# A change to a kernel

A Trainium2 kernel in raw Bass. Each change is traced through the code before it is run; then its result is given, and at the end why.

## The inputs

From the reference program:

~~~python
D_MODEL = 1024
BATCH = 1
SEQ = 256
DEPTH = 2
SSD_EXPAND = 2
SSD_INNER = SSD_EXPAND * D_MODEL
SSD_HEAD_DIM = 64
SSD_HEADS = SSD_INNER // SSD_HEAD_DIM
SSD_GROUPS = 4
SSD_STATE = 128
SSD_CONV = 5
SSD_CHUNK = 128
SSD_CONV_CH = SSD_INNER + 2 * SSD_GROUPS * SSD_STATE
DIFF_HEAD_DIM = 64
DIFF_HEADS = D_MODEL // (2 * DIFF_HEAD_DIM)
DIFF_WIDTH = DIFF_HEADS * 2 * DIFF_HEAD_DIM
Q_BLOCK = 128
ROPE_THETA = 10000.0
MEM_TOKENS = 256
CROSS_HEADS = 4
CROSS_HEAD_DIM = D_MODEL // CROSS_HEADS
CROSS_WIDTH = CROSS_HEADS * CROSS_HEAD_DIM
N_BRANCH = 3
IN_COLS = (SSD_INNER + SSD_CONV_CH + 2 * SSD_HEADS + 4 * DIFF_WIDTH
           + 2 * CROSS_WIDTH + N_BRANCH * D_MODEL)
DEEPNORM_ALPHA = (2 * DEPTH) ** 0.25
DEEPNORM_BETA = (8 * DEPTH) ** -0.25
NORM_EPS = 1e-5
N_META = 16
CONV_GROUPS = 8
CONV_GROUP_DIM = 64
D_CONV = CONV_GROUPS * CONV_GROUP_DIM
CONV_WIDTH = 3
MLA_HEADS = 8
QK_NOPE = 64
QK_ROPE = 32
V_HEAD = 64
Q_LORA = 256
KV_LORA = 128
NEG_INF = -1e30
def setup_inputs(seed=0):
    out = dict(first_inputs(seed))
    for name, value in second_inputs(seed + 1).items():
        if name != "x":
            out[name + "_2"] = value
    return out
def setup_inputs(seed=0):
    import zlib
    import numpy as np
    out = dict(_drawn_inputs(seed))
    spreads = {}
    factors = {'mem': 6.403,
     'conv_b': 8.0,
     'd_skip': 8.0,
     'ssd_norm_w': 8.0,
     'diff_lam': 8.0,
     'diff_norm_w': 8.0,
     'w_mem_kv': 6.037,
     'w_br_cross': 6.103,
     'gate_b': 8.0,
     'ln_g': 3.697,
     'ln_b': 3.611,
     'mix_b_gate_2': 8.0,
     'q_norm_g_2': 8.0,
     'kv_norm_g_2': 8.0}
    for name, (base, spread) in spreads.items():
        noise = np.random.default_rng([zlib.crc32(name.encode()), seed]).standard_normal(out[name].shape)
        drawn = base * np.exp(spread * noise) if base else spread * noise
        out[name] = __import__('jax').numpy.asarray(drawn.astype(out[name].dtype))
    for name, factor in factors.items():
        out[name] = (out[name] * factor).astype(out[name].dtype)
    return out
~~~

## The kernel

This version passes the check below. Parts that the changes do not touch are left out, as marked.

~~~python
import math
from contextlib import ExitStack
import concourse.bass as bass
from concourse import mybir
import numpy as np
F32 = mybir.dt.float32
F32R = mybir.dt.float32r
I32 = mybir.dt.int32
ACT = mybir.ActivationFunctionType
ALU = mybir.AluOpType
AXX = mybir.AxisListType.X
ds = bass.ds
P = 128
D = 1024
KT = D // P
DEPTH = 2
SEQ = 256
META = 16
TOK2 = META + SEQ
TOK_TILES = [(0, 128), (128, 128), (256, 16)]
SSD_INNER, SSD_HEADS, GROUPS, HEADS_PER_GROUP = 2048, 32, 4, 8
Z0, X0 = 0, SSD_INNER
B0 = X0 + SSD_INNER
C0 = B0 + GROUPS * P
DT0 = C0 + GROUPS * P
# ... lines 26 to 30 left out
CONV_TAPS, CONV_TILES = 5, 24
# ... lines 32 to 40 left out
MLA_HEADS, NOPE, ROPE, VH = 8, 64, 32, 64
# ... lines 42 to 45 left out
PB_CONVB, PB_NORM, PB_GATE, PB_LNG, PB_LNB, PB_DNW = 0, 24, 40, 64, 72, 80
PB_ROWS = 81
PA_ROWS = CONV_TAPS * CONV_TILES
PC_LNG, PC_LNB, PC_GATE, PC_CONV, PC_QN, PC_KVN = 0, 24, 48, 64, 76, 78
PC_ROWS = 79
K_ID = 0
# ... lines 52 to 58 left out
K_CAUS = K_SIN2 + TOK2
K_CAUS2 = K_CAUS + 3 * P
K_INV = K_CAUS2 + TOK2
K_EPS = K_INV + 1
K_SIGN = K_EPS + 3
K_SUB = K_SIGN + 1
K_COLS = K_SUB + P
EARLY_LOADS, LATE_LOADS = 7, 13
RAW = 2
PARTS = 4
# ... lines 69 to 75 stand in the diff
A_H, B_H, C_H, D_H = 0, 32, 64, 76
BASE2_Q, BASE2_H = DEPTH * L1_Q, SETUP_H + DEPTH * L1_H
L2_Q, L2_H = 46, 92
# ... lines 79 to 81 left out
SCRATCH = 10368
# ... lines 83 to 92 left out
TWO_PI = 2 * math.pi
C1 = 6.28125
C2 = float(np.float32(np.round((TWO_PI - C1) * 2 ** 20) / 2 ** 20))
C3 = TWO_PI - C1 - C2
MAGIC = 12582912.0
PI_DOWN = 3.1415925
def constants():
# ... lines 100 to 119 left out
    ang = (np.arange(TOK2, dtype=np.float32)[None, :] * inv2[:, None]).astype(np.float32)
    c[:QD, K_COS2:K_COS2 + TOK2] = 1.0
    for h in range(2):
        at = NOPE + h * (ROPE // 2)
# ... lines 124 to 132 left out
def build(nc, a):
    ctx = ExitStack()
    with ctx:
        def sb(name, shape, dt=F32):
            return ctx.enter_context(nc.sbuf_tensor(name, shape, dt))
        def sem(name):
            return ctx.enter_context(nc.semaphore(name))
        def overlaid(name, shape):
            at = -(-nc.sbuf_base // 32) * 32
# ... lines 142 to 145 left out
        const = sb("const", [P, K_COLS])
# ... lines 147 to 149 left out
        mem_hi = sb("mem_hi", [P, KT, SEQ], F32R)
        mem_lo = sb("mem_lo", [P, KT, SEQ], F32R)
        gates, gates_r = overlaid("gates", [P, 6144])
# ... lines 153 to 159 left out
        w_dt = sb("w_dt", [P, DEPTH, KT, 2 * SSD_HEADS])
        w_dt_hi = sb("w_dt_hi", [P, DEPTH, KT, 2 * SSD_HEADS], F32R)
        w_dt_lo = sb("w_dt_lo", [P, DEPTH, KT, 2 * SSD_HEADS], F32R)
        dt_bias = sb("dt_bias_b", [P, DEPTH, 64])
        neg_a = sb("neg_a", [P, DEPTH, 64])
        skip_all = sb("skip_all", [P, DEPTH, SSD_HEADS])
        skip = sb("skip", [P, DEPTH, 16])
        cosT = sb("cosT", [P, SEQ])
        sinT = sb("sinT", [P, SEQ])
# ... lines 169 to 178 left out
        ps = [ctx.enter_context(nc.psum_tensor(f"ps{i}", [P, 512], F32)) for i in range(8)]
        def view(buf, at, n, w):
            return buf[:, at:at + n * w].rearrange("p (n w) -> p n w", w=w)
        ident = const[:, K_ID:K_ID + P]
# ... lines 183 to 209 left out
        class Cut:
            def __init__(self, at=0):
                self.at = at
            def __call__(self, n, w):
                v = view(scratch, self.at, n, w)
                self.at += n * w
                assert self.at <= SCRATCH
# ... lines 217 to 224 stand in the diff
        lam_in = view(gates, 3328, DEPTH, 256)
# ... lines 226 to 232 stand in the diff
        xbc = cut(6, SEQ)
        xbc_t = cut(2, SEQ)
        z_t, z_silu = cut(2, SEQ), cut(4, SEQ)
        x_dt = cut(4, 512)
        cb = cut(1, 768)[:, 0, :]
        y_tmp = cut(1, SEQ)[:, 0, :]
        decay = view(big, 4096, 4, 768)
        dt_x = view(big, 4096, 8, 128)
        cut = Cut()
# ... lines 242 to 250 left out
        cut = Cut(8192)
        part = cut(6, SEQ)
        m_sum = cut(2, SEQ)
        cut = Cut()
        part2, m_sum2 = cut(4, TOK2), cut(2, TOK2)
        cut = Cut()
# ... lines 257 to 260 left out
        cut = Cut()
# ... lines 262 to 266 left out
        s_m, s_m2 = cut(2, 3 * P), cut(2, TOK2)
        p_h, p_h2, pT = view(scratch, 0, 2, 3 * P), view(scratch, 4 * TOK2, 2, TOK2), view(scratch, 8 * TOK2, 2, 432)
        out_tok = view(big, 0, 2, D)
        ident_in = sem("ident_in")
        x_in = [sem(f"x_half_in{h}") for h in range(2)]
        mem_in = [sem(f"mem_half_in{h}") for h in range(2)]
        pos_in = sem("positions_in")
# ... lines 274 to 280 stand in the diff
        lo_ready = sem("weights_lo_ready")
        gd = sem("tile_done")
        gf = [sem(f"bank_free{i}") for i in range(2)]
        out_done = sem("out_done")
        params_in = sem("params_in")
        names = ("idle_ready skip_ready mem_turned mem_ready x_turned xT_ready rows_turned rows_free late_turned late_free dt_hi_ready dt_lo_ready x_hi_ready mem_hi_ready rope_ready x_ready dt_done dt_pre dt_exp a_ready row_done row_hi row_ready cum_ready sel_ready rows_cleared first_tap conv_acc "
# ... lines 287 to 295 left out
        S = {n: sem(n) for n in names.split()}
# ... lines 297 to 305 left out
        def _(sp):
            def const_cols(c, n, s):
                sp.dma_start(const[:, c:c + n], a["constants"][:, c:c + n]).then_inc(s, 16)
            def load(s, dst, src):
                sp.dma_start(dst, src).then_inc(s, 16)
# ... lines 311 to 339 stand in the diff
                    load(late_rows_in, rows_c[at:at + n, :, :], src.rearrange("l b (t p) -> (b t) l p", p=P))
                for at, src in ((PC_QN, a["q_norm_g_2"]), (PC_KVN, a["kv_norm_g_2"])):
                    n = src.shape[1] // P
                    load(late_rows_in, rows_c[at:at + n, :, :], src.rearrange("l (t p) -> t l p", p=P))
                load(late_rows_in, meta_tok[0:META, 0, :], a["meta_tokens_2"])
            def unit(Q, u, l, *pieces):
                slot = slot_of(Q, 2 * u)
                moves = [(raw_at(slot)[:, k0:k0 + nk, c0:c0 + n], wcols(name, l, wk, nk, c, n)) for k0, nk, c0, n, name, wk, c in pieces]
                if turning(Q, 2 * u):
                    sp.wait_ge(lo_ready, 2 * RAW_FREED[2 * Q + u] + LO_CREDIT)
                else:
                    sp.wait_ge(lo_ready, 4 * Q + 2 * u + (LO_CREDIT - 2))
                for dst, src in moves:
                    sp.dma_start(dst, src).then_inc(wr[slot], 16)
# ... lines 354 to 356 left out
            def halves(Q, u, l, name, c, c2):
                unit(Q, u, l, (0, KT, 0, P, name, 0, c), (0, KT, P, P, name, 0, c2))
            for l in range(DEPTH):
                L = l * L1_Q
# ... lines 361 to 379 stand in the diff
                    Q = L + i * 4 + B_Q
                    for u, (name, c) in enumerate((("w_in", DQ0), ("w_in", DK0), ("w_in", DV0), ("w_in", CQ0),
                                                   ("w_mem_kv", 0), ("w_mem_kv", D), ("w_in", DG0), ("w_in", CG0))):
                        cols(Q, u, l, name, c + i * 256)
                with sp.Fori(0, 4) as i:
# ... lines 385 to 398 left out
            with sp.Fori(0, DEPTH) as l:
# ... lines 400 to 405 left out
                with sp.Fori(0, 4) as i:
# ... lines 407 to 409 left out
                    sp.wait_ge(gd, l * (2 * L2_H) + i * 10 + (2 * (BASE2_H + M3_H) - 4))
# ... lines 411 to 414 left out
                    sp.dma_start(w_ukv, wcols("w_ukv_2", l, 0, 1, i * 256, 256)).then_inc(S["mla_weights"], 16)
# ... lines 416 to 422 left out
            sp.wait_ge(S["out_copied_act"], 1)
            sp.dma_start(a["out"][0, 0:P, 0:512], out_tok[:, 0, 0:512]).then_inc(out_done, 16)
            sp.wait_ge(S["out_copied_dve"], 1)
            sp.dma_start(a["out"][0, P:2 * P, 0:512], out_tok[:, 1, 0:512]).then_inc(out_done, 16)
            sp.wait_ge(S["out_copied_act"], 2)
            sp.dma_start(a["out"][0, 0:P, 512:D], out_tok[:, 0, 512:D]).then_inc(out_done, 16)
            sp.wait_ge(S["out_copied_dve"], 2)
            sp.dma_start(a["out"][0, P:2 * P, 512:D], out_tok[:, 1, 512:D]).then_inc(out_done, 16)
            sp.wait_ge(out_done, 64)
        @block.gpsimd
        def _(pool):
            def add_bias(NL, n):
                pool.wait_ge(S["bias_ready"], NL + 1)
                pool.wait_ge(S["x_ready"], NL * KT + KT + KT)
                for o in range(KT):
                    x = xT[:, o, TOK2 - n:TOK2]
# ... lines 439 to 444 stand in the diff
                    pool.drain()
                    pool.tensor_copy(skip[h * 64:(h + 1) * 64, l, :],
                                     skip_all[h * 64:(h + 1) * 64, l, :].rearrange("p (t h) -> p h t", h=2)[:, h, :])
# ... lines 448 to 464 left out
        def _(pe):
# ... lines 466 to 493 left out
            mem = (mem_hi, mem_lo)
# ... lines 495 to 512 left out
            def mean_tiles(NL, n):
                pe.wait_ge(S["x_summed"], NL + 1)
                mm(ps[2][:, 0:n], const[:, K_SUB:K_SUB + P], x_sum[:, 0, 0:n], start=True, stop=True).then_inc(S["mean_done"], 1)
# ... lines 516 to 540 left out
            def idle_products(out, count):
                for j in range(count):
                    mm(out[:, 0:SEQ], idle[:, 0:P], idle, start=True, stop=True)
            def turn_tokens(tok, banks, arrived, turned):
                for b in range(4):
                    if b % 2 == 0:
                        pe.wait_ge(arrived[b // 2], 16)
                    for f in range(2 * b, 2 * b + 2):
                        for t in range(2):
                            m = pe.transpose(banks[b][:, (f % 2) * SEQ + t * P:(f % 2) * SEQ + (t + 1) * P],
# ... lines 551 to 564 stand in the diff
                for rows_x, n in ((rows_a, PA_ROWS), (rows_b, PB_ROWS)):
                    for l in range(DEPTH):
                        m = pe.transpose(ps[5][:, at:at + n], rows_x[0:n, l, :], const[0:n, K_ID:K_ID + n])
                        at += n
                m.then_inc(S["rows_turned"], 1)
            def turn_late():
                pe.wait_ge(late_rows_in, 16 * 7)
# ... lines 572 to 577 left out
            def first_tile():
# ... lines 579 to 584 left out
                    pe.wait_ge(S["x_ready"], j + 1)
                    m = mm(ps[0][:, 0:SEQ], w_hi[:, 0, j, :], x1[1][:, j, :], start=False, stop=(j == KT - 1))
                m.then_inc(gd, 1)
# ... lines 588 to 599 stand in the diff
                        for j in range(KT):
                            xh, xl = [x[:, j, META + t * P:META + (t + 1) * P] for x in (x_hi, x_lo)]
                            wh, wl = [w[:, ds(l, 1), j, :].rearrange("p a c -> p (a c)") for w in (w_dt_hi, w_dt_lo)]
                            mm(out, xh, wh, start=(j == 0), stop=False)
                            mm(out, xh, wl, start=False, stop=False)
                            m = mm(out, xl, wh, start=False, stop=(j == KT - 1))
                        m.then_inc(S["dt_done"], 1)
# ... lines 607 to 620 left out
                for g in range(GROUPS):
                    Q, T, G = L + g * 4 + A_Q, LH + g * 8 + A_H, l * GROUPS + g
                    if g == 0:
                        if l == 0:
# ... lines 625 to 635 stand in the diff
                    if l == g == 0:
                        pe.wait_ge(S["late_free"], 1)
                    pe.wait_ge(S["conv_ready"], G * 6 + 4)
                    for t in range(2):
                        for j in range(4):
                            m = pe.transpose(ps[4 + 3 * t][:, j * P:(j + 1) * P], xbc[:, j, t * P:(t + 1) * P], ident)
# ... lines 642 to 644 left out
                        m = mm(ps[6][:, t * SEQ:(t + 1) * SEQ], xbc[:, 4, t * P:(t + 1) * P], xbc[:, 5, :], start=True, stop=True)
                    m.then_inc(S["cb_done"], 1)
# ... lines 647 to 652 stand in the diff
                        pe.wait_ge(S["rows_cleared"], l + 1)
                    def spread_rows(j):
# ... lines 655 to 785 left out
                def project_out(Q, T, NL, x, n, merged, other_bank=0, heads=2):
                    pe.wait_ge(S["merged_ready"], merged + 3)
# ... lines 788 to 794 left out
                    pe.wait_ge(S["merged_ready"], merged + 4)
# ... lines 796 to 918 left out
        def _(act):
            def fn(out, in_, f, **kw):
                return act.activation(out, in_, f, **kw)
            def copy(out, in_, scale=1.0):
                return act.activation(out, in_, ACT.Copy, scale=scale)
# ... lines 924 to 926 left out
            def split(Q, p):
# ... lines 928 to 933 left out
                copy(w_hi[:, p % PARTS, :, :], raw_at(slot)[:, :, (p % 2) * P:(p % 2 + 1) * P]).then_inc(hi_ready, 1)
# ... lines 935 to 939 left out
            def first_squares(NL, b_col, params, n):
                copy(norm_bias[:, :], params[:, ds(b_col, KT)]).then_inc(S["bias_ready"], 1)
                c = slice(TOK2 - n, TOK2)
                for h in range(2):
                    act.wait_ge(S["centred"], NL * 2 + h + 1)
                    t = slice(2 * h, 2 * h + 2)
                    fn(squares[:, t, 0:n], xT[:, t, c], ACT.Square).then_inc(S["sq_ready"], 1)
            def square(T, o, n):
                act.wait_ge(gf[o % 2], T + o // 2 + 2)
                fn(squares[:, o, 0:n], xT[:, o, TOK2 - n:TOK2], ACT.Square).then_inc(S["sq_ready"], 1)
            def layer_norm(NL, eps, n, last_split, final=False):
                c = slice(TOK2 - n, TOK2)
                act.wait_ge(S["off_done"], NL + 1)
                fn(off2[:, 0:n], ps[4][:, 0:n], ACT.Square).then_inc(S["off_squared"], 1)
                act.wait_ge(S["var_ready"], NL + 1)
                fn(rstd_in[:, 0:n], rstd[:, 0:n], ACT.Sqrt, bias=const[:, K_EPS + eps:K_EPS + eps + 1]).then_inc(S["rstd_ready"], 1)
# ... lines 956 to 958 left out
                for o in range(KT):
                    act.wait_ge(S["ln_scaled"], NL * KT + o + 1)
                    fn(x_hi[:, o, c], xT[:, o, c], ACT.Identity, bias=norm_bias[:, o:o + 1]).then_inc(S["x_hi_ready"], 1)
# ... lines 962 to 973 stand in the diff
            for b in range(4):
                x_first(b)
# ... lines 976 to 978 left out
            at = 0
            for dst, pieces in ((pa_all, ((0, PA_ROWS, 0.5),)),
                                (pb_all, ((PB_CONVB, PB_NORM, 0.5), (PB_NORM, PB_GATE, 1.0), (PB_GATE, PB_LNG, 0.5), (PB_LNG, PB_ROWS, 1.0)))):
                n = dst.shape[2]
                for lo, hi, s in pieces:
# ... lines 984 to 992 stand in the diff
                fn(neg_a[:, :, :], neg_a[:, :, :], ACT.Exp).then_inc(S["nega_exp"], 1)
                copy(head_sel[2 * SSD_HEADS:P, :], const[2 * SSD_HEADS:P, K_ID:K_ID + SSD_HEADS])
                for r in (0, SSD_HEADS):
                    m = copy(head_sel[r:r + SSD_HEADS, :], const[r:r + SSD_HEADS, K_ID + r:K_ID + r + SSD_HEADS])
                m.then_inc(S["sel_ready"], 1)
                act.wait_ge(S["lam_dot"], 1)
                fn(stats[:, 4:8], stats[:, 0:4], ACT.Exp).then_inc(S["lam_exp"], 1)
            def x_copy(b):
                act.wait_ge(S["x_ready"], KT)
                copy(xT[:, 2 * b:2 * b + 2, META:TOK2], pair(x_banks[b])).then_inc(S["xT_ready"], 1)
            def late_copies():
                act.wait_ge(S["late_turned"], 1)
                for lo, hi, s in ((0, PC_GATE, 1.0), (PC_GATE, PC_CONV, 0.5), (PC_CONV, PC_ROWS, 1.0)):
                    copy(pc_all[:, :, lo:hi], ps[4][:, 0:DEPTH * PC_ROWS].rearrange("p (l n) -> p l n", l=DEPTH)[:, :, lo:hi], s)
                meta = ps[4][:, SEQ:SEQ + KT * META].rearrange("p (f s) -> p f s", f=KT)
                copy(xT[:, :, 0:META], meta)
# ... lines 1009 to 1015 stand in the diff
                for g in range(GROUPS):
                    Q, T, G = L + g * 4 + A_Q, LH + g * 8 + A_H, l * GROUPS + g
                    def conv_tanh(j):
                        act.wait_ge(S["conv_acc"], G * 6 + j + 1)
# ... lines 1020 to 1026 stand in the diff
                        done(T, j)
                        bank = {2: ps[6], 3: ps[5]}.get(j, ps[j % 2]) if g == 0 else ps[j % 2]
                        copy(conv_in[:, j, 2:2 + SEQ], bank[:, 0:SEQ]).then_inc(gf[j % 2], 1)
                        act.drain()
                        first = g * 4 + j if j < 4 else g + 16 + 4 * (j - 4)
# ... lines 1032 to 1037 stand in the diff
                            if j == 1:
                                small_params()
                            if j in (2, 3):
# ... lines 1041 to 1047 stand in the diff
                        done(T, 6 + j)
                        copy(z_silu[:, j, :], ps[j % 2][:, 0:SEQ])
                        if j >= 2:
                            act.wait_ge(S["conv_ready"], G * 6 + j + 3)
# ... lines 1052 to 1063 stand in the diff
                        act.drain()
                    cuts = ((0, 0, slice(0, 256), slice(0, 256)), (0, 1, slice(256, 384), slice(128, 256)),
                            (1, 0, slice(384, 512), slice(256, 384)), (1, 1, slice(512, 768), slice(256, 512)))
                    def decays(j):
                        act.wait_ge(S["bc_done"], G * 8 + j + 1)
                        for d, t, to, of in cuts:
                            at = d * SSD_HEADS + g * HEADS_PER_GROUP + j
# ... lines 1071 to 1075 left out
                        fn(decay[:, j % 4, :], expo[:, j % 2, :], ACT.Exp, scale=-1.0).then_inc(S["decay_ready"], 1)
                    def gate(j):
                        done(T, 10 + j)
                        fn(gate1[:, ds(g * 6 + j, 1), :].rearrange("p a s -> p (a s)"), ps[j % 2][:, 0:SEQ], ACT.Tanh, scale=0.5,
                           bias=pb_[:, ds(l * PB_ROWS + g * 6 + (PB_GATE + j), 1)]).then_inc(gf[j % 2], 1)
                        split(Q, 10 + j + 4)
                    def square_y(p):
# ... lines 1083 to 1085 left out
                        fn(y_sq[:, p % 2, :], y_ssd[:, g * 4 + p, :], ACT.Square).then_inc(S["y_squared"], 1)
# ... lines 1087 to 1101 left out
                def y_first(c):
                    copy(y_hi[:, 4 * c:4 * c + 4, :], y_all[:, 4 * c:4 * c + 4, :]).then_inc(S["y_hi_ready"], 1)
                for i in range(4):
                    Q, T, N = L + i * 4 + B_Q, LH + i * 8 + B_H, l * 4 + i
                    def evac(k, out, scale=1.0):
                        done(T, k)
                        copy(out, ps[k % 2][:, 0:SEQ], scale).then_inc(gf[k % 2], 1)
                    if l == i == 0:
                        dt_weights(1)
                    def rotate(pair):
# ... lines 1112 to 1114 left out
                        for r in range(0, P, DIFF_DIM // 2):
                            to = r ^ (DIFF_DIM // 2)
                            act.dma_start(qk[to:to + DIFF_DIM // 2, t, :], qk_raw[r:r + DIFF_DIM // 2, t, :]).then_inc(rot_in[pair], 16)
# ... lines 1118 to 1140 left out
                    if i == 0:
                        act.wait_ge(S["ssq_done"], l + 1)
                        copy(rs_ssd[:, 0, :], ps[7][:, 0:SEQ]).then_inc(S["ssd_sum"], 1)
# ... lines 1144 to 1154 left out
                    for h in range(2):
                        act.wait_ge(S["mix_turned"], N * 2 + h + 1)
                        copy(p_mixT[h].rearrange("p a b -> p (a b)"), ps[6 + h][:, :]).then_inc(S["mixT_ready"], 1)
                    for e in range(2):
                        done(T, 12 + e)
                        fn(dg[:, e, :], ps[e][:, 0:SEQ], ACT.Tanh, scale=0.5).then_inc(S["dg_tanh"], 1)
# ... lines 1161 to 1167 left out
                    fn(cg_t[:, 0, :], ps[0][:, 0:SEQ], ACT.Tanh, scale=0.5).then_inc(S["cg_tanh"], 1)
                    split(Q, 18)
                    act.wait_ge(S["pv_done"], N + 1)
                    fn(o_sq, ps[2][:, :], ACT.Square).then_inc(S["o_squared"], 1)
                    act.wait_ge(S["cturned"], N + 1)
                    copy(pcT.rearrange("p a b -> p (a b)"), ps[5][:, :]).then_inc(S["cT_ready"], 1)
# ... lines 1174 to 1176 left out
                    fn(cg_t[:, 1, :], ps[1][:, 0:SEQ], ACT.Tanh, scale=0.5).then_inc(S["cg_tanh"], 1)
# ... lines 1178 to 1183 left out
                    fn(o_rs, o_rs2, ACT.Sqrt).then_inc(S["o_rsq"], 1)
                    if i == 0:
                        fn(rs_ssd[:, 1, :], rs_ssd[:, 0, :], ACT.Sqrt, scale=1.0 / SSD_INNER,
                           bias=const[:, K_EPS + 2:K_EPS + 3]).then_inc(S["ssd_rs"], 1)
                for i in range(4):
# ... lines 1189 to 1200 left out
                    copy(x_hi[:, ds(i * 2, 2), META:TOK2], m_sum).then_inc(S["merged_hi"], 1)
# ... lines 1202 to 1211 left out
            def feed_forward(f, Q, T, NL, b_col, size, final=False):
                def hidden_hi(i, j):
                    act.wait_ge(gf[j], T + i * 2 + 3)
                    copy(h_hi[:, ds(i * 2 + j, 1), 0:size].rearrange("p a s -> p (a s)"), ff_h[:, j, 0:size]).then_inc(S["h_hi_ready"], 1)
                for j in range(2):
                    done(T, j)
                    fn(ff_t[:, j, 0:size], ps[j][:, 0:size], ACT.Tanh, scale=0.5).then_inc(S["ff_tanh"], 1)
# ... lines 1219 to 1224 left out
                with act.Fori(1, FT // 2) as i:
                    for j in range(2):
                        done(T + i * 2, j)
                        fn(ff_t[:, j, 0:size], ps[j][:, 0:size], ACT.Tanh, scale=0.5).then_inc(S["ff_tanh"], 1)
# ... lines 1229 to 1249 left out
            for l in range(DEPTH):
# ... lines 1251 to 1254 left out
                def evac(T, k, out, scale=1.0, m=P, bank=None):
                    done(T, k)
                    copy(out, (bank or ps[k % 2])[0:m, 0:TOK2], scale).then_inc(gf[k % 2], 1)
# ... lines 1258 to 1262 left out
                fn(lat_sq, lat_raw, ACT.Square).then_inc(S["lat_squared"], 1)
# ... lines 1264 to 1269 left out
                fn(lat_rs[:, 0:2, :], lat_rs[:, 0:2, :], ACT.Sqrt).then_inc(S["lrs_ready"], 1)
# ... lines 1271 to 1275 left out
                for i in range(4):
                    Q, T, N = L + i + M3_Q, LH + i * 5 + M3_H, l * 4 + i
                    def gate(j):
                        done(T, 6 + j)
                        fn(gate2[:, i * 4 + j, 0:size], ps[j % 2][:, 0:size], ACT.Tanh, scale=0.5,
                           bias=pc_[:, ds(row + i * 4 + (PC_GATE + j), 1)]).then_inc(gf[j % 2], 1)
                    for h in range(2):
                        done(T, h)
                        copy(q_head[0:QD, h, :], ps[h][0:QD, 0:TOK2], MLA_SCALE)
                        copy(q_rot[NOPE:QD, h, :], ps[h][QD:P, 0:TOK2], MLA_SCALE).then_inc(gf[h], 1)
# ... lines 1286 to 1288 left out
                    copy(v2_tok[:, 0, :], ps[0][:, 0:2 * VH]).then_inc(gf[0], 1)
                    done(T, 5)
                    copy(v2_tok[:, 1, :], ps[1][:, 0:2 * VH])
                    copy(v2_tok[0:META, 2, :], ps[1][0:META, 2 * VH:4 * VH]).then_inc(gf[1], 1)
# ... lines 1293 to 1295 left out
                    for h in range(2):
# ... lines 1297 to 1300 left out
                        fn(p_h2[0:META, h, :], s_m2[0:META, h, :], ACT.Exp, bias=stats[0:META, 34 + 3 * h:35 + 3 * h],
                           accum_out=stats[0:META, 40 + 3 * h:41 + 3 * h]).then_inc(S["p2_ready"], 1)
                    for h in range(2):
# ... lines 1304 to 1306 left out
                        copy(pT[0:META, h, 2 * TOK2 - P:2 * TOK2 - P + META],
                             ps[6 + h][0:META, 2 * TOK2 - P:2 * TOK2 - P + META]).then_inc(S["p2T_ready"], 1)
# ... lines 1309 to 1315 left out
                    copy(y2_hi[:, ds(i + 4, 1), :].rearrange("p a s -> p (a s)"), ps[2][:, 0:TOK2]).then_inc(S["mla_hi"], 1)
                    split(Q, 7)
                for q in range(4):
# ... lines 1319 to 1322 left out
                    copy(x_hi[:, 2 * q:2 * q + 2, TOK2 - size:TOK2], m_sum2[:, :, 0:size]).then_inc(S["merged_hi"], 1)
# ... lines 1324 to 1334 left out
            def out_copy(k):
                act.wait_ge(S["out_turned"], k + 1)
                copy(out_tok[:, k % 2, (k // 2) * 512:(k // 2 + 1) * 512], out_bank[k][:, :]).then_inc(S["out_copied_act"], 1)
            for o in range(KT):
                act.wait_ge(S["ln_scaled"], (4 * DEPTH - 1) * KT + o + 1)
                fn(xT[:, o, META:TOK2], xT[:, o, META:TOK2], ACT.Identity, bias=norm_bias[:, o:o + 1]).then_inc(S["x_out"], 1)
# ... lines 1341 to 1343 left out
        def _(v):
            tt, ts, stt = v.tensor_tensor, v.tensor_scalar, v.scalar_tensor_tensor
# ... lines 1346 to 1354 left out
            def wide(x, n):
                return x.unsqueeze(1).to_broadcast([x.shape[0], n, x.shape[1]])
            def split(Q, p):
                v.wait_ge(hi_ready, 4 * Q + p + 1)
                tt(w_lo[:, p % PARTS, :, :], raw_at(slot_of(Q, p))[:, :, (p % 2) * P:(p % 2 + 1) * P], wh_f[:, p % PARTS, :, :],
                   ALU.subtract).then_inc(lo_ready, 1)
# ... lines 1361 to 1391 stand in the diff
                tt(x_lo[:, t, META:TOK2], pair(x_banks[b]), xh_f[:, t, META:TOK2], ALU.subtract).then_inc(S["x_ready"], 2)
            for b in range(4):
# ... lines 1394 to 1397 left out
            def dt_weights(l):
                v.wait_ge(S["dt_hi_ready"], l + 1)
                tt(w_dt_lo[:, l, :, :], w_dt[:, l, :, :], w_dt_hi[:, l, :, :].bitcast(F32), ALU.subtract).then_inc(S["dt_lo_ready"], 1)
            def lam_products():
                v.wait_ge(params_in, 16 * 4)
# ... lines 1403 to 1419 left out
            def sum_tile(T, NL, o, scale, n, third=None):
# ... lines 1421 to 1424 left out
                if o < SUB:
                    stt(xT[:, o, c], xT[:, o, c], scale, p, ALU.mult, ALU.add).then_inc(gf[o % 2], 1)
# ... lines 1427 to 1434 left out
            def centre(NL, scale, n):
# ... lines 1436 to 1439 left out
                for h in range(2):
                    t = xT[:, 2 * h:2 * h + 2, c]
                    tt(t, t, wide(ps[2][:, 0:n], 2), ALU.subtract).then_inc(S["centred"], 1)
# ... lines 1443 to 1454 left out
            def layer_norm(NL, g_col, b_col, params, n, last_split, final=False):
# ... lines 1456 to 1462 left out
                def lower(o):
                    v.wait_ge(S["x_hi_ready"], NL * KT + KT + o + 1)
                    stt(x_lo[:, o, c], xT[:, o, c], params[:, ds(b_col + o, 1)], xh_f[:, o, c], ALU.add,
                        ALU.subtract).then_inc(S["x_ready"], 1)
# ... lines 1467 to 1469 left out
                tt(rstd[:, 0:n], ps[3][:, 0:n], off2[:, 0:n], ALU.subtract).then_inc(S["var_ready"], 1)
# ... lines 1471 to 1497 left out
                lower(5)
                scaled(7)
# ... lines 1500 to 1506 stand in the diff
                    bias_l = flat(dt_bias[:, ds(l, 1), :])
                    for t in range(2):
# ... lines 1509 to 1511 left out
                    stt(dt_x[:, 1, :], dt_x[:, 0, :], -1.0, dt_x[:, 0, :], ALU.mult, ALU.min).then_inc(S["dt_pre"], 1)
# ... lines 1513 to 1540 left out
                for g in range(GROUPS):
# ... lines 1542 to 1552 left out
                    def conv_silu(j):
                        v.wait_ge(S["conv_tanh"], G * 6 + j + 1)
                        stt(xbc[:, j, :], xbc_t[:, j % 2, :], 1.0, xbc[:, j, :], ALU.add, ALU.mult).then_inc(S["conv_ready"], 1)
                    def z_silu_tile(j):
                        read(T, 6 + j)
                        stt(z_silu[:, j, :], (z_t if j < 2 else xbc_t)[:, j % 2, :], 1.0, z_silu[:, j, :], ALU.add, ALU.mult)
# ... lines 1559 to 1568 stand in the diff
                    split(Q, 10)
                    split(Q, 11)
                    split(Q, 12)
                    if g == 0:
                        v.wait_ge(S["row_hi"], l + 1)
                        tt(cum_rows[SSD_HEADS:2 * SSD_HEADS, :], ps[3][0:SSD_HEADS, :], cum_rows[0:SSD_HEADS, :].bitcast(F32),
                           ALU.subtract).then_inc(S["row_ready"], 1)
                    for t in range(2):
                        v.wait_ge(S["xs_turned"], G * 2 + t + 1)
                        for d in range(2):
                            first = d * SSD_HEADS + g * HEADS_PER_GROUP
                            dt_wide = dt_tok[:, t, first:first + HEADS_PER_GROUP].unsqueeze(2).to_broadcast([P, HEADS_PER_GROUP, 64])
# ... lines 1581 to 1586 stand in the diff
                    tt(cb[:, 384:512], ps[6][:, 0:128], ml[:, P:2 * P], ALU.mult)
                    tt(cb[:, 512:768], ps[6][:, 256:512], ml, ALU.mult)
                    v.drain()
# ... lines 1590 to 1614 left out
                if l == 0:
                    v.wait_ge(S["rope_ready"], 1)
# ... lines 1617 to 1619 left out
                    v.wait_ge(S["xT_ready"], 4)
                def y_rest(c):
                    v.wait_ge(S["y_hi_ready"], l * 8 + c + 1)
                    t = slice(4 * c, 4 * c + 4)
                    tt(y_lo[:, t, :], y_all[:, t, :], y_hi[:, t, :].bitcast(F32), ALU.subtract).then_inc(S["y_split"], 1)
# ... lines 1625 to 1627 left out
                for i in range(4):
# ... lines 1629 to 1671 left out
                    def silu_gate(k, e, t_buf, out, ready):
                        v.wait_ge(S[ready], N * 2 + e + 1)
                        stt(out[:, e, :], t_buf[:, e, :], 1.0, ps[k % 2][:, 0:SEQ], ALU.add, ALU.mult).then_inc(gf[k % 2], 1)
# ... lines 1675 to 1708 left out
                    stt(flat(y_cross[:, ds(i * 2, 2), :]), ps[4][:, :], 0.5, flat(cg_s), ALU.mult, ALU.mult).then_inc(S["cross_ready"], 1)
# ... lines 1710 to 1713 left out
                for i in range(4):
# ... lines 1715 to 1735 left out
                    tt(x_lo[:, ds(i * 2, 2), META:TOK2], m_sum, xh_f[:, ds(i * 2, 2), META:TOK2], ALU.subtract).then_inc(S["merged_ready"], 1)
# ... lines 1737 to 1747 left out
            def feed_forward(f, Q, T, NL, g_col, b_col, size, final=False):
                def gated(i, j):
                    v.wait_ge(S["ff_tanh"], f * FT + i * 2 + j + 1)
                    stt(ff_g[:, j, 0:size], ff_t[:, j, 0:size], 1.0, ps[j][:, 0:size], ALU.add, ALU.mult).then_inc(gf[j], 1)
# ... lines 1752 to 1934 left out
~~~

## The check

Each version is built for the chip and then run in the instruction-level simulator with its race detector on. The run must end, and the outputs must be finite and agree with the reference within bounds. A version can fail by a data race, a semaphore race, a deadlock, NaN or inf, wrong values, a read of memory that it has not written, or a refusal by the build. The simulator fills memory that was never written with NaN and refuses most reads of bytes that still belong to an earlier tile.

## Change 1, to the kernel above

~~~diff
--- before.py
+++ after.py
@@ -69,7 +69,7 @@
 UNIT_INC = 32
 LO_CREDIT = 3
 WARM = 30
-WARM_MEM, WARM_X, WARM_W = 4, 4, 8
+WARM_X, WARM_W = 8, 8
 SETUP_H = 0
 L1_Q, L1_H = 42, 80
 A_Q, B_Q, C_Q, D_Q = 0, 16, 32, 40
@@ -217,8 +217,7 @@
                 return v
         cut = Cut()
         x_tok = cut(2, D)
-        cut = Cut(SCRATCH - 2 * D)
-        mem_tok = cut(2, D)
+        mem_tok = view(gates, 4096, 2, D)
         idle = gates[:, 0:SEQ]
         meta_tok = view(gates, 1536, 1, D)
         rows_a, rows_b, rows_c = [view(gates, 2560 + 256 * n, DEPTH, P) for n in range(3)]
@@ -226,7 +225,6 @@
         ang, red = view(gates, 3840, 1, SEQ), view(gates, 4096, 4, SEQ)
         pos_i = gates[:, 5120:5120 + SEQ].bitcast(I32)
         x_banks = (ps[2], ps[3], ps[4], ps[7])
-        mem_banks = (ps[5], ps[6], ps[0], ps[1])
         cut = Cut()
         conv_in = cut(6, SEQ + 4)
         expo = view(scratch, 0, 2, 768)
@@ -274,7 +272,7 @@
         tabs_in = sem("tabs_in")
         rows_in = sem("conv_rows_in")
         late_rows_in = sem("late_rows_in")
-        w_dt_in = sem("w_dt_in")
+        w_dt_in = [sem(f"w_dt_in{l}") for l in range(DEPTH)]
         rot_in = [sem("q_rotated_in"), sem("k_rotated_in")]
         wr = [sem(f"weights_in{i}") for i in range(RAW + 1)]
         hi_ready = sem("weights_hi_ready")
@@ -311,29 +309,24 @@
             def spread(src):
                 return src.unsqueeze(0).to_broadcast([P, src.shape[0]])
             const_cols(K_ID, P, ident_in)
-            load(pos_in, pos_i, spread(a["positions"][0]))
-            const_cols(K_INV, 5, pos_in)
-            for src, dst, s in ((a["mem"][0], mem_tok, mem_in), (a["x"][0], x_tok, x_in)):
+            def tokens_in(src, dst, s):
                 for h in range(2):
                     c = slice(h * (D // 2), (h + 1) * (D // 2))
                     sp.dma_start(dst[:, :, c], src.rearrange("(t p) d -> p t d", p=P)[:, :, c]).then_inc(s[h], 16)
-            def early_params():
-                load(rows_in, rows_a[0:PA_ROWS, :, :], a["conv_w"].rearrange("l k (t p) -> (k t) l p", p=P))
-                for at, src in ((PB_CONVB, a["conv_b"]), (PB_NORM, a["ssd_norm_w"]), (PB_LNG, a["ln_g"]),
-                                (PB_LNB, a["ln_b"]), (PB_DNW, a["diff_norm_w"])):
-                    n = src.shape[1] // P
-                    load(rows_in, rows_b[at:at + n, :, :], src.rearrange("l (t p) -> t l p", p=P))
-                load(rows_in, rows_b[PB_GATE:PB_GATE + 24, :, :], a["gate_b"].rearrange("l b (t p) -> (b t) l p", p=P))
+            tokens_in(a["x"][0], x_tok, x_in)
+            def step_weights(l):
+                load(w_dt_in[l], w_dt[:, l, :, :], a["w_in"][l].rearrange("(k p) c -> p k c", p=P)[:, :, DT0:DT0 + 64])
+            def step_params():
+                load(pos_in, pos_i, spread(a["positions"][0]))
+                const_cols(K_INV, 5, pos_in)
+                step_weights(0)
+                for dst, src in ((neg_a, a["a_log"]), (dt_bias, a["dt_bias"])):
+                    load(params_in, dst.rearrange("p l n -> p (l n)"), spread(src.rearrange("l d h -> (l d h)")))
+                load(params_in, skip_all.rearrange("p l n -> p (l n)"), spread(a["d_skip"].rearrange("l h -> (l h)")))
+                load(params_in, lam_in.rearrange("p l n -> p (l n)"), spread(a["diff_lam"].rearrange("l a b -> (l a b)")))
             def late_params():
                 const_cols(P, K_INV - P, tabs_in)
                 const_cols(K_SUB, P, tabs_in)
-                for l in range(DEPTH):
-                    load(w_dt_in, w_dt[:, l, :, :], a["w_in"][l].rearrange("(k p) c -> p k c", p=P)[:, :, DT0:DT0 + 64])
-                    if l == 0:
-                        for dst, src in ((neg_a, a["a_log"]), (dt_bias, a["dt_bias"])):
-                            load(params_in, dst.rearrange("p l n -> p (l n)"), spread(src.rearrange("l d h -> (l d h)")))
-                        load(params_in, skip_all.rearrange("p l n -> p (l n)"), spread(a["d_skip"].rearrange("l h -> (l h)")))
-                        load(params_in, lam_in.rearrange("p l n -> p (l n)"), spread(a["diff_lam"].rearrange("l a b -> (l a b)")))
                 for at, src in ((PC_LNG, a["ln_g_2"]), (PC_LNB, a["ln_b_2"]), (PC_GATE, a["mix_b_gate_2"]),
                                 (PC_CONV, a["conv_w_2"])):
                     n = src.shape[1] * src.shape[2] // P
@@ -361,19 +354,20 @@
                 for g in range(GROUPS):
                     Q = L + g * 4 + A_Q
                     cols(Q, 0, l, "w_in", X0 + g * 512)
-                    if l == g == 0:
-                        early_params()
                     cols(Q, 1, l, "w_in", X0 + 256 + g * 512)
                     if l == g == 0:
+                        step_params()
+                    if g == 0 and l:
+                        sp.wait_ge(S["merged_ready"], l * 4)
+                    halves(Q, 2, l, "w_in", B0 + g * P, C0 + g * P)
+                    if l == g == 0:
                         late_params()
-                    if g == 0:
-                        if l == 0:
-                            sp.wait_ge(S["mem_ready"], 4)
-                        else:
-                            sp.wait_ge(S["merged_ready"], l * 4)
-                    halves(Q, 2, l, "w_in", B0 + g * P, C0 + g * P)
                     cols(Q, 3, l, "w_in", Z0 + g * 512)
                     cols(Q, 4, l, "w_in", Z0 + 256 + g * 512)
+                    if l == g == 0:
+                        sp.wait_ge(S["rope_ready"], 1)
+                        tokens_in(a["mem"][0], mem_tok, mem_in)
+                        step_weights(1)
                     for j in range(3):
                         cols(Q, 5 + j, l, "w_in", GL0 + 256 * j + g * 768)
                 for i in range(4):
@@ -439,6 +433,30 @@
                     m = pool.tensor_tensor(x, x, norm_bias[:, o:o + 1].to_broadcast([P, n]), ALU.add)
                 m.then_inc(S["x_full"], 1)
             pool.memset(idle, 0.0).then_inc(S["idle_ready"], 1)
+            pts, ptt = pool.tensor_scalar, pool.tensor_tensor
+            pool.wait_ge(pos_in, 32)
+            an = ang[:, 0, :]
+            pool.tensor_copy(red[:, 2, :], pos_i)
+            pool.drain()
+            pts(an, red[:, 2, :], const[:, K_INV:K_INV + 1], None, ALU.mult)
+            pool.drain()
+            pts(red[:, 2, :], an, 1.0 / TWO_PI, MAGIC, ALU.mult, ALU.add)
+            pool.drain()
+            pts(red[:, 3, :], red[:, 2, :], -MAGIC, None, ALU.add)
+            for c in (C1, C2, C3):
+                pool.drain()
+                pts(red[:, 1, :], red[:, 3, :], -c, None, ALU.mult)
+                pool.drain()
+                ptt(an, red[:, 1, :], an, ALU.add)
+            pool.drain()
+            pts(red[:, 0, :], an, PI_DOWN, -PI_DOWN, ALU.min, ALU.max)
+            pts(red[:, 2, :], an, math.pi / 2, -TWO_PI, ALU.is_gt, ALU.mult)
+            pool.drain()
+            pts(red[:, 1, :], an, math.pi / 2, None, ALU.add)
+            pool.drain()
+            ptt(red[:, 1, :], red[:, 1, :], red[:, 2, :], ALU.add)
+            pool.drain()
+            pts(red[:, 1, :], red[:, 1, :], PI_DOWN, -PI_DOWN, ALU.min, ALU.max).then_inc(S["angles_ready"], 1)
             pool.wait_ge(params_in, 16 * 4)
             for l in range(DEPTH):
                 for h in range(2):
@@ -551,14 +569,18 @@
                                              tok[:, t, f * P:(f + 1) * P], ident)
                     m.then_inc(S[turned], 1)
             pe.wait_ge(S["idle_ready"], 1)
-            idle_products(ps[7], WARM_MEM)
+            idle_products(ps[7], WARM_X)
             pe.wait_ge(ident_in, 16)
-            turn_tokens(mem_tok, mem_banks, mem_in, "mem_turned")
-            idle_products(ps[7], WARM_X)
             turn_tokens(x_tok, x_banks, x_in, "x_turned")
-            pe.wait_ge(S["mem_ready"], 1)
             idle_products(ps[5], WARM_W)
-            pe.wait_ge(S["mem_ready"], 4)
+            def turn_mem(b):
+                pe.wait_ge(mem_in[b // 2], 16)
+                if b:
+                    pe.wait_ge(S["mem_ready"], b)
+                for f in range(2 * b, 2 * b + 2):
+                    for t in range(2):
+                        m = pe.transpose(ps[5][:, (f % 2) * SEQ + t * P:(f % 2) * SEQ + (t + 1) * P], mem_tok[:, t, f * P:(f + 1) * P], ident)
+                m.then_inc(S["mem_turned"], 1)
             def turn_rows():
                 pe.wait_ge(rows_in, 16 * EARLY_LOADS)
                 at = 0
@@ -588,12 +610,11 @@
                 turn_rows()
                 proj(0, 0, 1, 1, x1)
                 proj(0, 0, 2, 2, x1, own=ps[6])
-                pe.wait_ge(S["xT_ready"], 2)
-                pe.wait_ge(tabs_in, 32)
             tri_le, tri_ge = mu[:, 0:P], ml[:, P:2 * P]
             for l in range(DEPTH):
                 L, LH = l * L1_Q, l * L1_H + SETUP_H
                 def dt_tiles():
+                    pe.wait_ge(S["xT_ready"], 2)
                     pe.wait_ge(S["dt_lo_ready"], l + 1)
                     for t in range(2):
                         out = ps[2 + t][:, 0:64]
@@ -625,11 +646,15 @@
                             first_tile()
                         else:
                             first_three(Q, T, x1, l * KT, SEQ)
-                        dt_tiles()
+                            dt_tiles()
                     for k in range(3 if g == 0 else 0, 9):
                         if l == g == 0 and k == 3:
                             pe.wait_ge(S["rows_free"], 1)
+                        if l == 0 and g == 1 and k in (0, 2, 4, 6):
+                            turn_mem(k // 2)
                         proj(Q, T, k, k, x1, own=ps[5] if g == 0 and k == 3 else None)
+                        if l == g == 0 and k == 4:
+                            dt_tiles()
                         if l == g == 0 and k == 5:
                             pe.wait_ge(S["xT_ready"], 4)
                             turn_late()
@@ -647,6 +672,7 @@
                     if g == 0:
                         for k in range(9, 9 + 1):
                             proj(Q, T, k, k, x1)
+                        pe.wait_ge(tabs_in, 32)
                         cumulate()
                         pe.wait_ge(S["cum_ready"], l + 1)
                         pe.wait_ge(S["row_ready"], l + 1)
@@ -962,12 +988,30 @@
             taps, pb_, pc_ = [t[:, :, :].rearrange("p l n -> p (l n)") for t in (pa_all, pb_all, pc_all)]
             def pair(bank):
                 return bank[:, :].rearrange("p (f s) -> p f s", f=2)
-            for b in range(4):
+            def load(s, dst, src):
+                act.dma_start(dst, src).then_inc(s, 16)
+            load(rows_in, rows_a[0:PA_ROWS, :, :], a["conv_w"].rearrange("l k (t p) -> (k t) l p", p=P))
+            for at, src in ((PB_CONVB, a["conv_b"]), (PB_NORM, a["ssd_norm_w"]), (PB_LNG, a["ln_g"]),
+                            (PB_LNB, a["ln_b"]), (PB_DNW, a["diff_norm_w"])):
+                n = src.shape[1] // P
+                load(rows_in, rows_b[at:at + n, :, :], src.rearrange("l (t p) -> t l p", p=P))
+            load(rows_in, rows_b[PB_GATE:PB_GATE + 24, :, :], a["gate_b"].rearrange("l b (t p) -> (b t) l p", p=P))
+            def late_rows():
+                for at, src in ((PC_LNG, a["ln_g_2"]), (PC_LNB, a["ln_b_2"]), (PC_GATE, a["mix_b_gate_2"]),
+                                (PC_CONV, a["conv_w_2"])):
+                    n = src.shape[1] * src.shape[2] // P
+                    load(late_rows_in, rows_c[at:at + n, :, :], src.rearrange("l b (t p) -> (b t) l p", p=P))
+                for at, src in ((PC_QN, a["q_norm_g_2"]), (PC_KVN, a["kv_norm_g_2"])):
+                    n = src.shape[1] // P
+                    load(late_rows_in, rows_c[at:at + n, :, :], src.rearrange("l (t p) -> t l p", p=P))
+                load(late_rows_in, meta_tok[0:META, 0, :], a["meta_tokens_2"])
+            def mem_copy(b):
                 act.wait_ge(S["mem_turned"], b + 1)
-                copy(mem_hi[:, 2 * b:2 * b + 2, :], pair(mem_banks[b])).then_inc(S["mem_hi_ready"], 1)
-            act.wait_ge(S["angles_ready"], 1)
-            fn(sinT[:, :], red[:, 0, :], ACT.Sin, scale=const[:, K_SIGN:K_SIGN + 1])
-            fn(cosT[:, :], red[:, 1, :], ACT.Sin).then_inc(S["rope_ready"], 1)
+                copy(mem_hi[:, 2 * b:2 * b + 2, :], pair(ps[5])).then_inc(S["mem_hi_ready"], 1)
+            def rope_tables():
+                act.wait_ge(S["angles_ready"], 1)
+                fn(sinT[:, :], red[:, 0, :], ACT.Sin, scale=const[:, K_SIGN:K_SIGN + 1])
+                fn(cosT[:, :], red[:, 1, :], ACT.Sin).then_inc(S["rope_ready"], 1)
             def x_first(b):
                 act.wait_ge(S["x_turned"], b + 1)
                 copy(x_hi[:, 2 * b:2 * b + 2, META:TOK2], pair(x_banks[b])).then_inc(S["x_hi_ready"], 2)
@@ -984,9 +1028,8 @@
                     m = copy(dst[:, :, lo:hi], ps[5][:, at:at + DEPTH * n].rearrange("p (l n) -> p l n", l=DEPTH)[:, :, lo:hi], s)
                 at += DEPTH * n
             m.then_inc(S["rows_free"], 1)
-            act.wait_ge(tabs_in, 32)
             def dt_weights(l):
-                act.wait_ge(w_dt_in, 16 * DEPTH)
+                act.wait_ge(w_dt_in[l], 16)
                 copy(w_dt_hi[:, l, :, :], w_dt[:, l, :, :]).then_inc(S["dt_hi_ready"], 1)
             def small_params():
                 act.wait_ge(params_in, 16 * 4)
@@ -1009,7 +1052,10 @@
                 copy(x_hi[:, :, 0:META], meta).then_inc(S["late_free"], 1)
             x_copy(0)
             x_copy(1)
+            late_rows()
             dt_weights(0)
+            rope_tables()
+            act.wait_ge(S["idle_ready"], 1)
             for l in range(DEPTH):
                 L, LH = l * L1_Q, l * L1_H + SETUP_H
                 turned_layers = l + 1
@@ -1020,7 +1066,7 @@
                         if j >= 2:
                             act.wait_ge(S["conv_ready"], G * 6 + j - 1)
                         fn(xbc_t[:, j % 2, :], xbc[:, j, :], ACT.Tanh).then_inc(S["conv_tanh"], 1)
-                    zeros = view(const, K_CAUS2, 6, 2)
+                    zeros = view(gates, 0, 6, 2) if l == g == 0 else view(const, K_CAUS2, 6, 2)
                     copy(conv_in[:, :, 0:2], zeros)
                     copy(conv_in[:, :, 2 + SEQ:4 + SEQ], zeros)
                     for j in range(6):
@@ -1032,6 +1078,8 @@
                         fn(xbc[:, j, :], conv_in[:, j, 0:SEQ], ACT.Identity, scale=taps[:, ds(l * PA_ROWS + first, 1)],
                            bias=pb_[:, ds(l * PB_ROWS + first + PB_CONVB, 1)]).then_inc(S["first_tap"], 1)
                         split(Q, j + 4)
+                        if l == 0 and g == 1 and j in (0, 2, 4):
+                            mem_copy(j // 2)
                         if j:
                             conv_tanh(j - 1)
                         if l == g == 0:
@@ -1041,7 +1089,7 @@
                                 x_copy(j)
                             if j == 5:
                                 late_copies()
-                        if g == 0 and j == 2:
+                        if g == 0 and j == (2 if l else 4):
                             act.wait_ge(S["dt_pre"], l + 1)
                             fn(dt_x[:, 2, :], dt_x[:, 1, :], ACT.Exp).then_inc(S["dt_exp"], 1)
                     def z_tile(j):
@@ -1052,12 +1100,15 @@
                         fn((z_t if j < 2 else xbc_t)[:, j % 2, :], ps[j % 2][:, 0:SEQ], ACT.Tanh, scale=0.5).then_inc(gf[j % 2], 1)
                         split(Q, 6 + j + 4)
                     z_tile(0)
+                    if l == 0 and g == 1:
+                        mem_copy(3)
                     conv_tanh(5)
                     z_tile(1)
                     z_tile(2)
                     if g == 0:
                         z_tile(3)
                     if g == 0:
+                        act.wait_ge(tabs_in, 32)
                         act.wait_ge(S["row_done"], l + 1)
                         copy(cum_rows[0:SSD_HEADS, :], ps[3][0:SSD_HEADS, :]).then_inc(S["row_hi"], 1)
                         copy(cum_tok[:, :, :].rearrange("p t h -> p (t h)"), ps[2][:, 0:2 * 64]).then_inc(S["cum_ready"], 1)
@@ -1361,31 +1412,12 @@
             for s in (gf[0], gf[1], S["att_ready"], S["cross_ready"], S["mla_ready"]):
                 v.sem_inc(s, 1)
             v.sem_inc(lo_ready, LO_CREDIT)
-            v.wait_ge(pos_in, 32)
-            an = ang[:, 0, :]
-            v.tensor_copy(red[:, 2, :], pos_i)
-            v.drain()
-            ts(an, red[:, 2, :], const[:, K_INV:K_INV + 1], None, ALU.mult)
-            v.drain()
-            ts(red[:, 2, :], an, 1.0 / TWO_PI, MAGIC, ALU.mult, ALU.add)
-            v.drain()
-            ts(red[:, 3, :], red[:, 2, :], -MAGIC, None, ALU.add)
-            for c in (C1, C2, C3):
-                v.drain()
-                stt(an, red[:, 3, :], -c, an, ALU.mult, ALU.add)
-            v.drain()
-            ts(red[:, 0, :], an, PI_DOWN, -PI_DOWN, ALU.min, ALU.max)
-            ts(red[:, 2, :], an, math.pi / 2, -TWO_PI, ALU.is_gt, ALU.mult)
-            v.drain()
-            stt(red[:, 1, :], an, math.pi / 2, red[:, 2, :], ALU.add, ALU.add)
-            v.drain()
-            ts(red[:, 1, :], red[:, 1, :], PI_DOWN, -PI_DOWN, ALU.min, ALU.max).then_inc(S["angles_ready"], 1)
             def pair(bank):
                 return bank[:, :].rearrange("p (f s) -> p f s", f=2)
-            for b in range(4):
+            def mem_rest(b):
                 v.wait_ge(S["mem_hi_ready"], b + 1)
                 t = slice(2 * b, 2 * b + 2)
-                tt(mem_lo[:, t, :], pair(mem_banks[b]), mem_hi[:, t, :].bitcast(F32), ALU.subtract).then_inc(S["mem_ready"], 1)
+                tt(mem_lo[:, t, :], pair(ps[5]), mem_hi[:, t, :].bitcast(F32), ALU.subtract).then_inc(S["mem_ready"], 1)
             def x_rest(b):
                 v.wait_ge(S["x_hi_ready"], 2 * b + 2)
                 t = slice(2 * b, 2 * b + 2)
@@ -1500,7 +1532,6 @@
                 lower(6)
                 lower(7)
                 last_split()
-            v.wait_ge(tabs_in, 32)
             for l in range(DEPTH):
                 L, LH = l * L1_Q, l * L1_H + SETUP_H
                 def dt_exponent():
@@ -1559,10 +1590,14 @@
                     for j in range(6):
                         conv(j)
                         split(Q, j + 4)
+                        if l == 0 and g == 1 and j in (0, 2, 4):
+                            mem_rest(j // 2)
                         if j:
                             conv_silu(j - 1)
-                        if g == 0 and j == 1:
+                        if g == 0 and j == (1 if l else 3):
                             dt_exponent()
+                    if l == 0 and g == 1:
+                        mem_rest(3)
                     conv_silu(5)
                     if g == 0:
                         dt_softplus()
@@ -1581,6 +1616,7 @@
                             m = tt(x_dt[:, 2 * d + t, :].rearrange("p (h c) -> p h c", c=64),
                                    ps[4 + 3 * t][:, :].rearrange("p (h c) -> p h c", c=64), dt_wide, ALU.mult)
                     m.then_inc(S["xdt_ready"], 1)
+                    v.wait_ge(tabs_in, 32)
                     v.wait_ge(S["cb_done"], G + 1)
                     tt(cb[:, 0:256], ps[6][:, 0:256], mu, ALU.mult)
                     tt(cb[:, 256:384], ps[6][:, 384:512], mu[:, 0:P], ALU.mult)
~~~

### Trace

1. The diff in order.
 - Constants: WARM_MEM goes; WARM_X is 8.
 - `mem_tok` moves from scratch to gates 4096..6144; `mem_banks` goes.
 - `w_dt_in` becomes one semaphore per layer.
 - SP: x first, mem later; `early_params` leaves; `step_params` is new; `late_params` loses the step weights and parameters.
 - SP layer loop: new call places, and mem plus `step_weights(1)` after `rope_ready`.
 - Pool: the angle arithmetic moves here from Vector.
 - PE: mem transposes move to g=1 through ps[5]; `dt_tiles` moves behind k=4; the `tabs_in` wait moves.
 - ACT: issues `rows_in` loads, defines `late_rows`, `mem_copy`, `rope_tables`, calls them; zeros come from gates; `dt_exp` moves to j=4.
 - Vector: angle block removed, `mem_rest` added, `dt_exponent` at j=3, `tabs_in` wait moved.

2. Gates columns: idle 0..256, meta_tok 1536..2560, rows_a/b/c 2560..3328, lam_in 3328..3840, ang 3840..4096, red 4096..5120, pos_i 5120..5376, mem_tok 4096..6144. Can the mem load overwrite angles in use? SP runs `sp.wait_ge(S["rope_ready"], 1)` first. That increment sits on ACT's last Sin, which follows `angles_ready`, the last Pool write. All red and pos_i uses precede it, so the overlap closes.

3. Can gate1 overwrite mem_tok? `g * 6 + j` tiles of 256 give 0..1536 for g=0, 1536..3072 for g=1, 3072..4608 for g=2. The mem transposes finish by k=6 of g=1, and the g=2 gate waits for a later PE tile through `done`. This closes.

4. Pool arithmetic. `pos_in` reaches 32 through positions and the five columns at K_INV, which hold K_INV, three K_EPS and K_SIGN. Operands are SBUF, legal for Pool. Each dependent pair has a `pool.drain()`; red 0 and red 2 are independent. The operations are columnwise within the same partitions, so each Q7 core reads only its own 16 partitions, as the Trainium skill's GPSIMD page describes. The fused step became multiply, then add. Nothing here fails visibly.

5. `w_dt_in[l]` gets 16 from one DMA each; ACT waits for `w_dt_in[l], 16`. Layer 1's is issued after the mem loads, and ACT's `dt_weights(1)` is in the B stage. This closes.

6. `rows_in`: ACT issues 1 + 5 + 1 = 7 loads, and PE waits `16 * EARLY_LOADS` = 112. SP's `early_params` and its call are both removed, so each piece of rows_a and rows_b is written once. This closes.

7. `late_rows_in`: the same question. Is SP's copy removed? In `late_params` the diff drops the step part only. The loop `for at, src in ((PC_LNG, a["ln_g_2"]), ...` remains as context, and the lines under it stay: four rows_c loads, two for PC_QN and PC_KVN, and the load into `meta_tok[0:META, 0, :]`. That is 7 DMAs. `late_params()` is still called at l=g=0, after `halves(Q, 2, ...)`.

8. ACT's new `late_rows` has the same seven loads to the same destinations and the same semaphore, and `late_rows()` runs after `x_copy(1)`. So rows_c[0:79] and meta_tok are each written twice, once from SP's queue and once from ACT's; the semaphore's total is 14 * 16 = 224. PE still has `pe.wait_ge(late_rows_in, 16 * 7)` = 112.

9. Does something order the two sets? ACT's set follows `x_ready` >= 8. SP's set follows only its own unit waits on `lo_ready`; with LO_CREDIT 3, unit 2 needs at most a few low splits. Neither path waits for `late_rows_in`, so neither set's completion is known to the other. The Trainium skill's DMA page says that DMAs, even through one engine, are not ordered in their writes, and that only the completion semaphore orders them. Two writes of the same bytes are therefore unordered on every schedule. Identical values do not order the accesses.

10. The consumer: at 112 the PE may have counted any mixture of SP and ACT increments, so its transpose of rows_c and meta_tok can read while the other set writes. That is also a semaphore ambiguity, a second face of the same fault, met at k=5 of g=0, after both sets could already have been issued. The bytes written twice are the earlier event.

11. Remaining waits. `mem_in` gets 16 per half. `turn_mem(b)` for b>0 waits for `mem_ready` b; PE k=2 needs Vector's `mem_rest(0)` at j=0, which needs ACT's `mem_copy(0)` at j=0, which needs only PE k=0. The last, b=3 at k=6, needs `mem_rest(2)` at j=4. No cycle. Other ps[5] users in the g=0 tail, if any, would be in omitted lines, so ordering against those cannot be settled.

12. `dt_exponent` at j=3 needs `dt_done`, given by PE behind k=4; proj 4 needs the release of bank 0 at k=2, which ACT gives at j=2. ACT waits for `dt_pre` at j=4, behind Vector's j=3. This runs forward.

13. `tabs_in`: mu/ml on Vector, cumulate on PE and ACT's work before `cum_rows` each have a wait of 32. The early zeros come from gates 0..12, memset by Pool and awaited with `idle_ready`; g=1 reads const after ACT's g=0 wait. This closes.

14. Weighing: the duplicated late loads are certain on every schedule. Two DMA queues write rows_c and meta_tok with no order, and a half-count wait then admits the PE read. The write-write conflict comes first, so the forecast is a data race, with a semaphore race as the nearest alternative.

Verdict before the run: it fails with a data race (chance of passing: 4 in 100).

### Result

The version failed with a data race.

~~~text
RaceCondition: Single-core race (core 0)
WRITE(gates) without proper synchronization with prior op WRITE(gates) that updates late_rows_in to 16, but this WRITE only waited on late_rows_in >= 0. Both are SDMA packets (numbered per (queue, engine) ring, over the whole run, in the order their producers registered them): prior is packets on HWDGE queue of SP (qSPDynamicHW) engines 0,1,2,3,4,5,6,7,8,9,10,11 (#18 on engine 0); current is packets on HWDGE queue of Activation (qActDynamicHW) engines 0,1,2,3,4,5,6,7,8,9,10,11 (#7 on engine 0): different DMA queues, and nothing but a waited semaphore orders packets across queues. Remedy: wait  [cut]
Prior Instruction I-77 :  SP DMACopy out=[dt.float32@gates_set+3072:[[6144, 24], [128, 2], [1, 128]]] in=[dt.float32@in_ln_g_2_set:[[128, 24], [3072, 2], [1, 128]]] queue=qSPDynamicHW mode=Copy oob_is_err=True cce_op=AluOpType.bypass single_packet=False ant_dge_precooked=True  update:S[late_rows_in]+=16
Current Instruction I-15881 : ACT DMACopy out=[dt.float32@gates_set+3072:[[6144, 24], [128, 2], [1, 128]]] in=[dt.float32@in_ln_g_2_set:[[128, 24], [3072, 2], [1, 128]]] queue=qActDynamicHW mode=Copy oob_is_err=True cce_op=AluOpType.bypass single_packet=False ant_dge_precooked=True  update:S[late_rows_in]+=16
~~~

## Trying a fix

Steps 7 to 9 found this fault: I-77 (SP, #18) and I-15881 (ACT, #7) are both the `ln_g_2` load into `gates` column 3072, unordered across queues. The message is cut after "Remedy: wait". Each destination needs one writer; SP's seven loads go, keeping the change's new `late_rows`.

~~~diff
--- before.py
+++ after.py
@@ -328,12 +328,4 @@
                 const_cols(P, K_INV - P, tabs_in)
                 const_cols(K_SUB, P, tabs_in)
-                for at, src in ((PC_LNG, a["ln_g_2"]), (PC_LNB, a["ln_b_2"]), (PC_GATE, a["mix_b_gate_2"]),
-                                (PC_CONV, a["conv_w_2"])):
-                    n = src.shape[1] * src.shape[2] // P
-                    load(late_rows_in, rows_c[at:at + n, :, :], src.rearrange("l b (t p) -> (b t) l p", p=P))
-                for at, src in ((PC_QN, a["q_norm_g_2"]), (PC_KVN, a["kv_norm_g_2"])):
-                    n = src.shape[1] // P
-                    load(late_rows_in, rows_c[at:at + n, :, :], src.rearrange("l (t p) -> t l p", p=P))
-                load(late_rows_in, meta_tok[0:META, 0, :], a["meta_tokens_2"])
             def unit(Q, u, l, *pieces):
                 slot = slot_of(Q, 2 * u)
~~~

With SP's seven loads gone, ACT's 4 + 2 + 1 loads write `rows_c` and `meta_tok` once, and `late_rows_in` ends at 112, exactly what the PE awaits. ACT issues them before its layer loop, so the wait at k=5 can be met, and `tabs_in` still reaches 32. The remaining risk is a second fault hidden so far, above all the mem transposes through `ps[5]` at g=1, whose earlier readers may stand in left-out lines. Chance of passing: 80 in 100.

The patched version passed the check.

The run confirms that one writer for `rows_c` and `meta_tok` clears the report, and that no further fault shows in the simulator; the patched version was not run on a chip. The patch cures the fault: the duplicate writes are gone and no wait was added. It gives up only SP's issue of these loads, which now stand on ACT behind `x_copy(1)`. The forecast's doubt about `ps[5]` rested on left-out lines.

## Why change 1 failed

The deciding rule is in the message and in the Trainium skill's DMA page: across queues, nothing but a waited completion semaphore orders the packets of two DMAs. Before the change SP alone issued these loads, each to its own rows.

Both copies carry equal bytes, so the reported pair alone stores the same values. A chip could still be harmed (not run): PE's count could be reached from a mixture of both sets before some row had landed from either.

The trace in hindsight. The forecast was right. Steps 7 to 9 decided it: the context lines kept in `late_params` against the added `late_rows`, with no wait between the queues.

Step 11 says `mem_copy(0)` "needs only PE k=0". False: on ACT it also stands behind `split(Q, j + 4)`, whose lines are partly left out. The patched run ended, so no cycle forms there in the simulator.

Step 3 places `gate1` in gates from left-out lines, and the definition of `done` is left out too. Step 11's doubt about other users of ps[5] rested on left-out lines; the patched version keeps that code and passed, which settles it for the simulator.

Step 12 rests on what `proj` waits for, which is left out. At l=g=0 tile k=2 stands in `ps[6]` (`own=ps[6]`), not in bank 0; only its release is counted on `gf[0]`.

Step 10's second fault, the wait of 112 against 224, is absent from the patched version, which issues only seven loads.

To carry over. When a change moves DMA loads to another engine's queue, check that the old issuer's lines are really removed or that a waited semaphore orders the two writes, and count all increments on the shared semaphore against the value waited for. An increment that the wait did not count is safe if it is ordered after the wait or after the increments that it counted.
